# A change to a kernel

A Trainium2 kernel in raw Bass. Each change is traced through the code before it is run; then its result is given, and at the end why.

## The inputs

From the reference program:

~~~python
D_MODEL = 1024
BATCH = 1
SEQ = 512
DEPTH = 2
N_A = DEPTH // 2
N_B = DEPTH - N_A
N_VRES = max(N_A - 1, 0)
HEAD_DIM = 64
N_HEADS = D_MODEL // HEAD_DIM
D_FF = 4 * D_MODEL
DECAY_LORA = 64
AAA_LORA = 64
MV_LORA = 32
GATE_LORA = 160
Q_BLOCK = 128
N_MOD = 6
NORM_EPS = 1e-6
GN_EPS = 64e-5
L2_EPS = 1e-12
CTX_LEN = 256
GRID_W = 64
N_MIXERS = 2
EXPAND = 2
D_INNER = EXPAND * D_MODEL
MLSTM_HEADS = 4
MLSTM_HEAD_DIM = D_INNER // MLSTM_HEADS
CHUNK = 64
CONV_K = 3
FOURIER_GROUPS = 8
FOURIER_GROUP_DIM = D_INNER // FOURIER_GROUPS
N_MLSTM_LAYERS = (DEPTH + 1) // 2
N_FOURIER_LAYERS = DEPTH // 2
LAST_MLSTM = ((DEPTH - 1) // N_MIXERS) * N_MIXERS
EPS = 1e-6
H = MLSTM_HEADS
DH = MLSTM_HEAD_DIM
_drawn_inputs = setup_inputs
def setup_inputs(seed=0):
    out = dict(first_inputs(seed))
    for name, value in second_inputs(seed + 1).items():
        if name != "x":
            out[name + "_2"] = value
    return out
def setup_inputs(seed=0):
    import zlib
    import numpy as np
    out = dict(_drawn_inputs(seed))
    spreads = {}
    factors = {'rw_w1': 8.0,
     'rw_w2': 8.0,
     'rw_kk': 3.925,
     'rw_ka': 3.745,
     'rw_lnw': 4.175,
     'rw_lnb': 6.234,
     'kv_norm_g': 8.0,
     'kv_mod_b': 8.0,
     'kv_kg': 8.0,
     'fx_qg': 8.0,
     'm_conv_b_2': 2.97,
     'm_b_i_2': 8.0}
    for name, (base, spread) in spreads.items():
        noise = np.random.default_rng([zlib.crc32(name.encode()), seed]).standard_normal(out[name].shape)
        drawn = base * np.exp(spread * noise) if base else spread * noise
        out[name] = __import__('jax').numpy.asarray(drawn.astype(out[name].dtype))
    for name, factor in factors.items():
        out[name] = (out[name] * factor).astype(out[name].dtype)
    return out
~~~

## The kernel

This version passes the check below. Parts that the changes do not touch are left out, as marked.

~~~python
from contextlib import ExitStack
import numpy as np
import concourse.bass as bass
from concourse import mybir
F32 = mybir.dt.float32
F32R = mybir.dt.float32r
ACT = mybir.ActivationFunctionType
ALU = mybir.AluOpType
AX = mybir.AxisListType
ds = bass.ds
P = 128
T = 512
D = 1024
KT = D // P
# ... lines 15 to 18 left out
ET = E2 // P
CH = 64
NC = T // CH
BLK = 2048
# ... lines 23 to 29 stand in the diff
def cols(v):
    return np.ascontiguousarray(np.asarray(v).reshape(-1, P).T)
def blocks(w, width=256, kt=8):
    w = np.asarray(w)
# ... lines 34 to 43 left out
def stream(x):
    def mlp(i):
        up, down = x["mlp_up"][i], x["mlp_down"][i]
# ... lines 47 to 82 left out
    for h in range(4):
        c, after = slice(512 * h, 512 * (h + 1)), slice(512 * (h + 1), 512 * (h + 2))
        gate = np.zeros((1, P, 12, P), wif.dtype)
        for t in range(3):
            for d in range(2):
                part = wif[d, t, c].reshape(4, P, 8).transpose(1, 0, 2)
# ... lines 89 to 105 left out
def vectors(x):
# ... lines 107 to 118 left out
    pair = [cols(x[n][0]) for n in ("rw_kk", "rw_ka", "rw_rk", "rw_lnw", "rw_lnb")]
# ... lines 120 to 126 left out
    bias = np.zeros((P, 1), np.float32)
# ... lines 128 to 134 left out
def constants():
# ... lines 136 to 141 left out
    up, upi = same * (i[:, None] < i[None]), same * (i[:, None] <= i[None])
# ... lines 143 to 145 left out
    c["keep"] = np.tile(np.arange(T) % CH != 0, (P, 1))
# ... lines 147 to 160 left out
def layout(x):
    seq = stream(x)
    vec, con = vectors(x), constants()
# ... lines 164 to 173 left out
    vat, cat = {}, {}
    for table, parts in ((vat, vec), (cat, con)):
        at = 0
# ... lines 177 to 186 left out
class Engine:
    def __init__(self, book, name):
        self.book, self.name, self.latest = book, name, None
        self.made, self.took = {}, {}
    def up(self, sem):
        self.made[sem] = self.made.get(sem, 0) + 1
        self.latest = sem
        return sem, 1
# ... lines 195 to 202 left out
    def last(self):
        return self.latest, self.book.base.get(self.latest, 0) + self.made[self.latest]
    def need(self, sem, k=1):
        self.took[sem] = self.took.get(sem, 0) + k
        return sem, self.book.base.get(sem, 0) + self.took[sem]
    def again(self, sem):
        n = self.took.get(sem, 0)
        self.took[sem] = n + 1
        if isinstance(n, int) and n == 0:
            return []
        return [(sem, self.book.base.get(sem, 0) + n)]
    def loop(self, e, n, body):
        made, took, latest = dict(self.made), dict(self.took), self.latest
        body(Dry(), 0)
        dm = {s: v - made.get(s, 0) for s, v in self.made.items()}
        dt = {s: v - took.get(s, 0) for s, v in self.took.items()}
        def at(start, step, i):
            return {s: start.get(s, 0) + (i * step[s] if step[s] else 0) for s in step}
        self.latest = latest
        with e.Fori(0, n) as i:
            self.made, self.took = at(made, dm, i), at(took, dt, i)
            body(e, i)
        self.made, self.took = at(made, dm, n), at(took, dt, n)
class Book:
    def __init__(self, nc, ctx):
        self.nc, self.ctx, self.base, self.sems = nc, ctx, {}, {}
        self.engines = [Engine(self, n) for n in ("pe", "act", "dve", "pool", "sp")]
    def sem(self, name):
        if name not in self.sems:
            self.sems[name] = self.ctx.enter_context(self.nc.semaphore(name))
        return self.sems[name]
# ... lines 234 to 238 left out
def program(nc, A, out, plan, vat, cat, stop=None):
    ctx = ExitStack()
    with ctx:
        book = Book(nc, ctx)
        PE, AC, VE, GP, SP = book.engines
        sem = book.sem
        def fixed(name, shape, dt=F32):
            return ctx.enter_context(nc.sbuf_tensor(name, shape, dt))
# ... lines 247 to 253 left out
        vec = fixed("vec_sb", [P, A["vec"].shape[1]])
# ... lines 255 to 268 left out
        def tiles(name, at, n=None, dt=F32, shape=None):
            shape = shape or [P, n, T]
            words = int(np.prod(shape[1:]))
            assert at * T + words <= NT * T, (name, at, words, NT)
            if name not in named:
                named[name] = nc.alloc_sbuf_tensor_at(name, shape, dt, offset=off0 + at * 2048)
            return named[name]
        ps = ctx.enter_context(nc.psum_tensor("ps", [P, 8, 512], F32))
# ... lines 277 to 279 left out
        def C(name):
            at, width = cat[name]
            return con[:, at:at + width]
        ident, ones, head = C("ident"), C("ones"), C("head")
# ... lines 284 to 299 left out
        def settle(e):
            e.nop(nofuse=True)
# ... lines 302 to 365 left out
        acc_free = [sem(f"acc_free{b}") for b in range(NACC)]
# ... lines 367 to 425 left out
        def norm_pe(e, bank_no, n=T):
            e.wait_ge(*PE.need(sem("square_added"), KT - 1))
            e.matmul(ps[:, bank_no, :n], ones, rms[:, 1, :n], start=True, stop=True).then_inc(*PE.up(sem("square_sum")))
        def norm_act(e, src, bank_no, shift=None, n=T, hi=None):
# ... lines 430 to 434 left out
            e.activation(rms[:, 0, :n], ps[:, bank_no, :n], ACT.Sqrt, bias=C("epsn"),
                         scale=1.0 / D).then_inc(*AC.up(sem("rms")))
            if hi is not None:
                for k in range(KT):
                    e.wait_ge(*AC.need(sem("scaled")))
                    e.activation(hi(k), nt[:, k % 2, :n], ACT.Identity,
                                 bias=shift(k)).then_inc(*AC.up(sem("rounded")))
        def norm_dve(e, src, gain, shift=None, n=T, hi=None, lo=None, plain=None):
# ... lines 443 to 507 left out
                sp.dma_start(vec[:], A["vec"]).then_inc(*SP.up16(sem("vec_loaded")))
# ... lines 509 to 553 left out
        w_sb, a_sb, r_sb, k_sb, v_sb = (tiles(n, 33 + 8 * j, KT) for j, n in enumerate(
# ... lines 555 to 558 left out
        with nc.Block() as block:
# ... lines 560 to 583 left out
            def _(dve):
# ... lines 585 to 598 left out
                def hidden_low(x, lo, hi):
                    dve.wait_ge(*VE.need(sem("hid_high")))
                    dve.tensor_tensor(lo, x, hi.bitcast(F32), ALU.subtract).then_inc(*VE.up(sem("hid_ready")))
# ... lines 602 to 605 left out
                for n in range(2):
                    rr = slice(64 * n, 64 * n + 64)
# ... lines 608 to 613 left out
            def _(act):
                def high(buf, tiles_=range(KT)):
                    for k in tiles_:
                        act.wait_ge(*AC.need(sem("mixed")))
                        act.activation(buf[0][:, k], mix[:, k % 2], ACT.Copy).then_inc(*AC.up(sem("mix_high")))
                def read_out(dst, func, bias=0.0, rows=slice(0, P)):
                    b = bank()
                    act.wait_ge(*AC.need(acc_ready))
                    act.activation(dst, ps[rows, b], func, bias=bias).then_inc(*AC.up(acc_free[b]))
                def hidden(x, func, hi, rows=slice(0, P)):
                    read_out(x, func, rows=rows)
                    act.wait_ge(*AC.last())
                    act.activation(hi, x, ACT.Copy).then_inc(*AC.up(sem("hid_high")))
# ... lines 627 to 630 left out
                for n, func in enumerate((ACT.Tanh, ACT.Copy)):
                    rr = slice(64 * n, 64 * n + 64)
                    hidden(hid[rr, 0], func, hidh[rr, 0], rr)
                high(A_)
                for to, buf in ((k_sb, B_), (v_sb, A_)):
                    for k in range(KT):
# ... lines 637 to 639 left out
                        else:
                            read_out(to[:, k], ACT.Copy)
                            high(buf, (k,))
                for k in range(KT):
                    read_out(w_sb[:, k], ACT.Sigmoid, V("w0", k))
                for k in range(KT):
                    read_out(a_sb[:, k], ACT.Sigmoid, V("a0", k))
                for n in range(2):
# ... lines 648 to 659 stand in the diff
        xav = work("xav", 2, [P, 4, 2, P])
# ... lines 661 to 681 stand in the diff
            return buf[:, ds(i, 1)].rearrange("p a t -> p (a t)")
        def chunks(ap):
            return ap.rearrange("p (c t) -> p c t", t=CH)
        with nc.Block() as block:
# ... lines 686 to 717 left out
            def _(pe):
                n_act, n_dve = WKV_ACT, WKV_DVE
                def turn_of(e, i, conditions=COND_TURN):
                    ready, last, made = {}, {}, {"a": 0, "v": 0}
                    seen, wanted = {"a": 0, "v": 0}, []
                    def wait_for_wanted():
                        for to, s, tot in (("a", ev_a, n_act), ("v", ev_v, n_dve)):
                            latest = max([n for t, n in wanted if t == to] + [0])
                            if latest > seen[to]:
                                e.wait_ge(s, book.base.get(s, 0) + i * tot + latest)
                                seen[to] = latest
                        wanted.clear()
                    if not isinstance(i, int) or i:
                        e.wait_ge(ev_a, book.base.get(ev_a, 0) + i * n_act)
                        e.wait_ge(ev_v, book.base.get(ev_v, 0) + i * n_dve)
                    def unit(name, to, products, n=256, transpose=False):
                        b = wkv_bank[name]
                        if b in last:
                            wanted.append(last[b])
                        wait_for_wanted()
                        o = products(b)
                        made[to] += 1
                        ready[name] = last[b] = (to, made[to])
                        o.then_inc(*PE.up(to_act if to == "a" else to_dve))
# ... lines 742 to 761 left out
                    taken = [0]
                    def cond_block():
                        if taken[0] == conditions:
                            return
                        k = taken[0]
                        taken[0] += 1
                        e.wait_ge(*PE.need(sem("cond_summed")))
                        for j in range(2):
# ... lines 770 to 785 stand in the diff
                            return vs[:, c].rearrange("p a t -> p (a t)")
                        G = range(2)
                        for g in G:
                            mats("GB", "v", g, 512, (m(bb), arw))
                        for g in G:
                            mats("GA", "v", g, 256, (m(ar, 0), m(bb)))
                        for g in G:
                            turned("BT", "a", g, m(bb))
# ... lines 794 to 845 left out
                        yb = wkv_bank["Y", half]
# ... lines 847 to 851 left out
                        for c in range(4):
# ... lines 853 to 859 left out
                            unit(("S", half, c), "v", state)
                            yc = ps[:, yb, c * P:(c + 1) * P]
                            e.matmul(yc, fg[:, c, 1], abrb[:, c, 1], start=True, stop=False)
                            e.matmul(yc, vt[:, c], akrk[:, c, 1], start=False, stop=False)
                            o = e.matmul(yc, old, adt[:, c], start=False, stop=True)
# ... lines 865 to 891 stand in the diff
                                "p a t -> p (a t)")), ACT.Copy)
                        o.then_inc(*AC.up(sem("v_twice")))
                        for name, to in (("BT", bt), ("AT", xav), ("KT", kt), ("A2", a2), ("A2T", a2t), ("AV", xav),
                                         ("A4", ad), ("A4T", adt), ("A8", a2), ("TD", a2t), ("M", ad), ("MT", adt),
                                         ("M2", a2), ("FG", fg)):
                            for g in range(2):
                                cc = slice(2 * g, 2 * g + 2)
                                n = 512 if name == "FG" else 256
                                if name == "FG":
                                    dst = to[:, cc].rearrange("p c a t -> p (c a t)")
                                elif name == "AT":
                                    dst = to[:, cc, 0]
                                elif name == "AV":
                                    dst = to[:, cc, 1]
                                else:
                                    dst = to[:, cc].rearrange("p c t -> p (c t)")
                                src = ps[:, b[name, half, g], :n]
                                if name in ("AT", "AV"):
# ... lines 910 to 968 stand in the diff
                            return ps[:, b[name, half, g], :n]
                        def bc(z, k, n):
                            return z.rearrange("p (a n) -> p a n", a=1).broadcast_to([P, k, n])
                        def add(name, g, to, other):
                            e.wait_ge(*VE.need(to_dve))
                            taken(e.tensor_tensor(to[:, cc(g)], src(name, g).rearrange("p (c t) -> p c t", c=2),
                                                  other, ALU.add))
                        def masked(name, g, to, mask):
                            e.wait_ge(*VE.need(to_dve))
                            return e.tensor_tensor(to, src(name, g).rearrange("p (c t) -> p c t", c=2), mask, ALU.mult)
                        for g in range(2):
                            e.wait_ge(*VE.need(to_dve))
# ... lines 981 to 988 left out
                        for g in range(2):
                            e.wait_ge(*VE.need(to_dve))
# ... lines 991 to 993 left out
                        for g in range(2):
                            taken(masked("VT", g, vt[:, cc(g)], bc(head, 2, P)))
                        for name in ("P2", "P3", "P4", "Q", "T"):
                            for g in range(2):
                                add(name, g, pt, pt[:, cc(g)])
                        for g in range(2):
                            add("PHI", g, ad, bc(ident, 2, P))
                        for g in range(2):
# ... lines 1002 to 1020 stand in the diff
            n = [c for _, m, c in plan if m == name][0]
            lo, hi = part[0], part[1] or n
            q = firsts[name][1] + lo
            if hi - lo <= 2:
                for j in range(hi - lo):
                    block_of(e, q + j, 0, xhi, xlo, nk, width, **kw)
# ... lines 1027 to 1033 left out
        def add_to_x(e, gate, n=KT):
            def four(f, i):
                for j in range(4):
# ... lines 1037 to 1039 left out
                    f.scalar_tensor_tensor(xt, ps[:, b], gate(4 * i + j), xt, ALU.mult,
                                           ALU.add).then_inc(*VE.up(acc_free[b]))
# ... lines 1042 to 1044 left out
        with nc.Block() as block:
# ... lines 1046 to 1058 left out
            def _(act):
                for k in range(KT):
                    act.wait_ge(*AC.need(acc_free[k % NACC]))
                    act.activation(hh[:, k], yg[:, k % 2], ACT.Copy).then_inc(*AC.up(sem("rounded")))
                act.dma_start(x_sb[:], A["xT"]).then_inc(*AC.up16(sem("x_again")))
            @block.vector
            def _(dve):
# ... lines 1066 to 1076 left out
                chain = sem("dve")
# ... lines 1078 to 1130 left out
                            pe.wait_ge(*PE.need(sem("mid_ready"), KT))
# ... lines 1132 to 1147 left out
                                for w in AC.again(sem("mid_ready")):
# ... lines 1149 to 1168 left out
                                                ALU.subtract).then_inc(*VE.up(sem("mid_ready")))
# ... lines 1170 to 1181 left out
        with nc.Block() as block:
# ... lines 1183 to 1211 left out
            def _(dve):
                VE.skip(acc_ready, KT + 1)
                chain = sem("dve")
# ... lines 1215 to 1257 left out
        with nc.Block() as block:
            @block.tensor
            def _(pe):
# ... lines 1261 to 1263 left out
                def two_heads(e, i):
                    for j in range(2):
# ... lines 1266 to 1269 left out
                        o.then_inc(*PE.up(sem("qk_sum")))
# ... lines 1271 to 1282 left out
            def _(act):
                def two_heads(e, i):
                    for j, src in enumerate((q_sb, kk_sb)):
                        e.wait_ge(sem("qk_sum"), book.base[sem("qk_sum")] + 2 * i + j - 1)
                        settle(e)
                        e.activation(qk_sq[:, j], one_of(src, i), ACT.Square).then_inc(*AC.up(sem("qk_squared")))
                AC.loop(act, KT, two_heads)
                act.wait_ge(sem("qk_sum"), book.base[sem("qk_sum")] + 2 * KT)
                act.activation(qk_rms[:], ps[:, 5:7, :64], ACT.Sqrt, bias=C("epsn"),
                               scale=1.0 / 64).then_inc(*AC.up(sem("qk_rms")))
                for h in range(16):
                    act.wait_ge(*AC.need(acc_ready))
                    act.activation(fall[:, h], ps[:, h % 4], ACT.Copy).then_inc(*AC.up(acc_free[h % 4]))
                act.wait_ge(*AC.need(sem("qk_rows"), 2))
                act.activation(rows[:], ps[:16, 5:7], ACT.Copy).then_inc(*AC.up(sem("rows_ready")))
            @block.vector
            def _(dve):
# ... lines 1300 to 1302 left out
                dve.reciprocal(qk_rms[:], qk_rms[:]).then_inc(*VE.up(sem("qk_inverse")))
        qn, kn = tiles("qn", 24, shape=[P, T]), tiles("kn", 25, shape=[P, T])
        vp = tiles("vp", 28, shape=[P, 4, P])
        otile = tiles("otile", 29, shape=[P, T])
        sc, pr = tiles("sc", 64, 4), tiles("pr", 68, 2)
        ptr = tiles("ptr", 70, 4)
        oh, ol = tiles("oh", 48, KT, F32R), tiles("ol", 32, KT, F32R)
# ... lines 1310 to 1316 stand in the diff
        phase_start()
        scored, read, turned_read = sem("scores"), sem("scores_read"), sem("turned_read")
        with nc.Block() as block:
            @block.tensor
            def _(pe):
                def prepare(e):
                    e.wait_ge(*PE.need(sem("pair_ready")))
# ... lines 1324 to 1327 left out
                def scores(e, i, n, free=None):
                    h, t = items[n]
                    rr = slice(64 * h, 64 * h + 64)
                    if free is not None:
                        e.wait_ge(read, book.base.get(read, 0) + NI * i + free + 1)
                    e.matmul(ps[:, score_bank[n], :P * (t + 1)], qn[rr, P * t:P * t + P], kn[rr, :P * (t + 1)],
                             start=True, stop=True).then_inc(*PE.up(scored))
                def turned(e, i, n):
                    h, t = items[n]
                    e.wait_ge(*PE.need(sem("p_ready")))
                    if n >= 2:
                        e.wait_ge(turned_read, book.base.get(turned_read, 0) + NI * i + n - 1)
# ... lines 1340 to 1342 left out
                def values(e, i, h):
                    rr = slice(64 * h, 64 * h + 64)
                    if h == 0:
                        e.wait_ge(*PE.need(sem("v_copied")))
                        e.wait_ge(sem("o_gated"), book.base.get(sem("o_gated"), 0) + 2 * i)
                    e.wait_ge(turned_read, book.base.get(turned_read, 0) + NI * i + 4 * h + 4)
# ... lines 1349 to 1351 left out
                def turn_of(e, i, more=True):
                    scores(e, i, 2)
                    for n in range(NI):
                        if n + 3 < NI:
                            scores(e, i, n + 3, n)
                        elif more and n == 5:
                            prepare(e)
                        elif more:
                            scores(e, i, n - 6, n)
                        if n == 4:
                            values(e, i, 0)
                        turned(e, i, n)
                    values(e, i, 1)
# ... lines 1365 to 1370 left out
            def _(act):
                def select(e, i):
                    for h in range(2):
                        src = ident[:16, ds(2 * i + h, 1)] if not isinstance(i, int) else ident[:16, 2 * i + h:2 * i + h + 1]
                        o = e.activation(pair_sel[:, 64 * h:64 * h + 64], src.broadcast_to([16, 64]), ACT.Copy)
                    o.then_inc(*AC.up(sem("pair_ready")))
                def exp(e, n):
# ... lines 1378 to 1382 left out
                def turn_of(e, i, more=True):
                    for n, (h, t) in enumerate(items):
                        if n + 1 < NI:
                            exp(e, n + 1)
                        elif more:
                            exp(e, 0)
                        e.wait_ge(*AC.need(sem("p_turned")))
                        e.activation(ptr[:, 0:t + 1, P * t:P * t + P], ps[:, 4 + n % 2, :P * (t + 1)].rearrange(
                            "p (s t) -> p s t", t=P), ACT.Copy).then_inc(*AC.up(turned_read))
                        if n == 0:
                            e.activation(vp[:], vtok[:, :, ds(i * P, P)], ACT.Copy).then_inc(*AC.up(sem("v_copied")))
                        if n == 1 and more:
                            select(e, i + 1)
# ... lines 1396 to 1400 left out
            def _(dve):
                chain = sem("dve")
                dve.tensor_scalar(qgs[:], V("qg", 0), 0.125, None, ALU.mult).then_inc(*VE.up(chain))
                dve.wait_ge(*VE.last())
                def step(e, o, s=chain):
                    o.then_inc(*VE.up(s))
                    e.wait_ge(*VE.last())
# ... lines 1408 to 1430 left out
                def gate(e, i, h):
                    rr = slice(64 * h, 64 * h + 64)
                    e.wait_ge(*VE.need(sem("o_done")))
                    step(e, e.tensor_tensor(otile[rr], ps[rr, 6], one_of(g_sb, i)[rr], ALU.mult), sem("o_gated"))
                def turn_of(e, i, more=True):
                    for n in range(NI):
                        divide(e, n)
                        if n + 2 < NI:
                            softmax(e, i, n + 2)
                        elif more:
                            softmax(e, i + 1, n - 6)
                        if n == 5 and more:
                            prepare(e, i + 1)
                        if n == 5:
                            gate(e, i, 0)
                    gate(e, i, 1)
                    step(e, e.tensor_copy(one_of(oh, i), otile[:]))
                    step(e, e.tensor_tensor(one_of(ol, i), otile[:], one_of(oh, i).bitcast(F32), ALU.subtract))
# ... lines 1449 to 1492 left out
        for src, gain_no, shift, part, n in ((x_sb, 5, ada0[:, 0, 0:8], LAT, T), (ctx_sb, 6, ada0[:, 1, 0:8],
                                                                                   slice(0, TX), TX)):
# ... lines 1495 to 1515 left out
        HM = 4
# ... lines 1517 to 1538 left out
            def taken(what, h, n):
                return acc_taken, book.base.get(acc_taken, 0) + place[what, h, n] + 1
# ... lines 1541 to 1694 left out
                def step(o, s=None):
                    o.then_inc(*VE.up(s or sem("dve")))
                    dve.wait_ge(*VE.last())
# ... lines 1698 to 1755 left out
                def spread(i, n):
                    if n == 0 and i >= 2:
                        pe.wait_ge(*PE.need(sem("h_dev")))
                    if n >= 2 or (i == 1 and n == 0):
                        pe.wait_ge(*PE.need(sem("spread_taken"), 1 if n else 2))
                    rr = slice(32 * (n // 2), 32 * (n // 2) + 4)
                    one = ident[rr, 32 * (n // 2) + i:32 * (n // 2) + i + 1].broadcast_to([4, P])
                    pe.matmul(ps[:, 6 + n % 2], one, nrow[rr, n % 2], start=True, stop=True).then_inc(*PE.up(sem("spread")))
# ... lines 1764 to 1810 left out
                    act.wait_ge(*AC.need(sem("spread")))
# ... lines 1812 to 1868 left out
                def step(o, s=None):
                    o.then_inc(*VE.up(s or sem("dve")))
                    dve.wait_ge(*VE.last())
# ... lines 1872 to 2123 left out
def kernel(**inputs):
# ... lines 2125 to 2127 left out
    arrays, plan, vat, cat = layout(x)
    nc = bacc.Bacc("TRN2", target_bir_lowering=False, num_devices=1)
    A = {n: nc.dram_tensor(n, a.shape, F32, kind="ExternalInput").ap() for n, a in arrays.items()}
# ... lines 2131 to 2135 left out
~~~

## The check

Each version is built for the chip and then run in the instruction-level simulator with its race detector on. The run must end, and the outputs must be finite and agree with the reference within bounds. A version can fail by a data race, a semaphore race, a deadlock, NaN or inf, wrong values, a read of memory that it has not written, or a refusal by the build. The simulator fills memory that was never written with NaN and refuses most reads of bytes that still belong to an earlier tile.

## Change 1, to the kernel above

~~~diff
--- before.py
+++ after.py
@@ -23,7 +23,9 @@
 RAW, SPL = 2, 2
 COND_TURN = 12
 NACC = 4
-LAGGED = (*(f"acc_free{b}" for b in range(NACC)), "mat_by_act", "mat_by_dve", "mid_ready", "qk_sum", "qk_sum",
+LAGGED = (*(f"{n}{j}" for n in ("kk_squared", "kk_summed", "scale_used", "centred", "bonus_used", "y_summed")
+            for j in range(2)), "scale_spread",
+          *(f"acc_free{b}" for b in range(NACC)), "mat_by_act", "mat_by_dve", "mid_ready", "qk_sum", "qk_sum",
           "o_gated", "gt_used0", "gt_used1", "gt_used2", "gt_used3")
 HALF = 0.6065306597126334
 NORM_EPS, GN_EPS = 1e-6, 64e-5
@@ -648,12 +650,11 @@
                     hidden(hidg[:, n], ACT.Sigmoid, sgh[:, n])
         if stop == "proj":
             return finish_debug([w_sb, a_sb, r_sb, k_sb, v_sb])
-        w = iter([0, 1, 2, 3] + list(range(8, 33)))
+        w = iter(range(8, 33))
         def work(name, n=1, shape=None):
             at = [next(w) for _ in range(n)]
             assert at[-1] - at[0] == n - 1
             return tiles(name, at[0], n, shape=shape or [P, 4, P])
-        t1, t2, t3, t4 = (work(f"t{j}", shape=[P, T]) for j in range(1, 5))
         ar = work("ar", 2, [P, 4, 2, P])
         abrb = work("abrb", 2, [P, 4, 2, P])
         akrk = work("akrk", 2, [P, 4, 2, P])
@@ -661,21 +662,26 @@
         fg = work("fg", 2, [P, 4, 2, P])
         bb, kb, bt, kt, vt, ad, adt, aot, pt, a2, a2t = (work(n) for n in (
             "bb", "kb", "bt", "kt", "vt", "ad", "adt", "aot", "pt", "a2", "a2t"))
-        kkn, wc, yt = (work(n, shape=[P, T]) for n in ("kkn", "wc", "yt"))
         st = work("st", shape=[P, 2, P])
-        pv = fixed("pv", [P, 5])
+        wend = fixed("wend", [P, NC * KT])
+        pair_sel = fixed("pair_sel", [16, P])
+        (kraw, ksq, cum, prev), (ep, en, e3, kkn) = ([tiles(n, at + 2 * j, 2) for j, n in enumerate(names_)]
+                                                     for at, names_ in ((10, ("kraw", "ksq", "cum", "prev")),
+                                                                        (20, ("ep", "en", "e3", "kkn"))))
+        gain = tiles("gain", 0, 2)
+        inv, inv_row = tiles("inv", 2, shape=[P, 64]), tiles("inv_row", 3, shape=[16, T])
+        tb, ysq, zb = (tiles(n, at, 2) for n, at in (("tb", 30), ("ysq", 12), ("zb", 0)))
         to_act, to_dve, ev_a, ev_v = sem("mat_for_act"), sem("mat_for_dve"), sem("mat_by_act"), sem("mat_by_dve")
         vs = tiles("vs", 73, shape=[P, 4, 2, CH])
         WKV_STEPS = ("GB", "GA", "BT", "GK", "AT", "KT", "VT", "A2", "A2T", "AV", "P2", "A4", "A4T", "P3", "A8", "P4",
                      "TD", "M", "MT", "Q", "M2", "T", "FG", "PHI", "E")
         WKV_DVE_STEPS = ("GB", "GA", "GK", "VT", "P2", "P3", "P4", "Q", "T", "PHI", "E")
-        WKV_ACT = 2 * (2 * (len(WKV_STEPS) - len(WKV_DVE_STEPS)) + 1) + 2
-        WKV_DVE = 2 * (2 * len(WKV_DVE_STEPS) + 4) + 2
-        wkv_order = ["norm", "bonus"]
+        WKV_ACT = 2 * (2 * (len(WKV_STEPS) - len(WKV_DVE_STEPS)) + 1)
+        WKV_DVE = 2 * (2 * len(WKV_DVE_STEPS) + 4)
+        wkv_order = []
         for half in range(2):
             wkv_order += [(n, half, g) for n in WKV_STEPS for g in range(2)] + [("Y", half)]
             wkv_order += [("S", half, c) for c in range(4)]
-        wkv_order += ["mean", "var"]
         wkv_bank = {n: j % 7 for j, n in enumerate(wkv_order)}
         phase_start()
         def tile_of(buf, i):
@@ -770,16 +776,11 @@
                             o = e.matmul(ps[:, 7, ds(i * 2 * COND_TURN + 2 * k + j, 1)], csum[:, k, j * P:(j + 1) * P],
                                          ones[:, 0:1], start=True, stop=True)
                         o.then_inc(*PE.up(sem("cond_taken")))
-                    def headsum(name, to, src):
-                        unit(name, to, lambda b: e.matmul(ps[:, b], head, src[:], start=True, stop=True))
-                    e.wait_ge(*PE.need(sem("kk_squared")))
-                    headsum("norm", "a", t1)
-                    e.wait_ge(*PE.need(sem("rk_ready")))
-                    headsum("bonus", "v", t2)
                     def m(buf, part=None):
                         return (lambda c: buf[:, c]) if part is None else (lambda c: buf[:, c, part])
                     for half in range(2):
                         e.wait_ge(*PE.need(sem("bd_ready")))
+                        e.wait_ge(*PE.need(sem("kb_ready")))
                         def arw(c):
                             return ar[:, c].rearrange("p a t -> p (a t)")
                         def vdup(c):
@@ -865,27 +866,60 @@
                         o.then_inc(*PE.up(to_act))
                         made["a"] += 1
                         last[yb] = ("a", made["a"])
-                    wanted.append(last[yb])
-                    headsum("mean", "v", yt)
-                    e.wait_ge(*PE.need(sem("y_squared")))
-                    headsum("var", "a", t1)
                     assert made == {"a": n_act, "v": n_dve}, made
+                def head_squares(e, i, j, src, bank_no, s):
+                    for t in range(4):
+                        o = e.matmul(ps[:, bank_no, ds(2 * (2 * i + j) + 16 * t, 2)], src[:, j, P * t:P * t + P],
+                                     head[:, 0:P:64], start=True, stop=True)
+                    o.then_inc(*PE.up(s))
+                def inverse_rows():
+                    pe.wait_ge(*PE.need(sem("inverse")))
+                    for t in range(4):
+                        o = pe.transpose(ps[:16, 6, P * t:P * t + P], inv[:, 16 * t:16 * t + 16], ident)
+                    o.then_inc(*PE.up(sem("rows_turned")))
+                def spread(e, j):
+                    e.wait_ge(*PE.need(sem("pair_ready")))
+                    for w_ in PE.again(sem(f"scale_used{j}")):
+                        e.wait_ge(*w_)
+                    e.matmul(ps[:, j], pair_sel[:], inv_row[:], start=True, stop=True).then_inc(*PE.up(sem("scale_spread")))
+                def kk_sums(e, i):
+                    for j in range(2):
+                        e.wait_ge(*PE.need(sem(f"kk_squared{j}")))
+                        head_squares(e, i, j, ksq, 5, sem(f"kk_summed{j}"))
+                PE.loop(pe, KT // 2, kk_sums)
+                inverse_rows()
+                PE.loop(pe, KT // 2, lambda e, i: (spread(e, 0), spread(e, 1)))
                 PE.loop(pe, KT - 1, turn_of)
                 turn_of(pe, KT - 1, conditions=0)
+                pe.wait_ge(ev_a, book.base.get(ev_a, 0) + KT * WKV_ACT)
+                pe.wait_ge(ev_v, book.base.get(ev_v, 0) + KT * WKV_DVE)
+                def y_sums(e, i):
+                    for j in range(2):
+                        for w_ in PE.again(sem(f"centred{j}")):
+                            e.wait_ge(*w_)
+                        e.matmul(ps[:, j], head, tile_of(w_sb, 2 * i + j), start=True,
+                                 stop=True).then_inc(*PE.up(sem("mean_ready")))
+                    for j in range(2):
+                        e.wait_ge(*PE.need(sem("rk_ready")))
+                        for w_ in PE.again(sem(f"bonus_used{j}")):
+                            e.wait_ge(*w_)
+                        e.matmul(ps[:, 2 + j], head, tb[:, j], start=True, stop=True).then_inc(*PE.up(sem("bonus_ready")))
+                    for j in range(2):
+                        e.wait_ge(*PE.need(sem("y_squared")))
+                        head_squares(e, i, j, ysq, 5, sem(f"y_summed{j}"))
+                PE.loop(pe, KT // 2, y_sums)
+                inverse_rows()
+                PE.loop(pe, KT // 2, lambda e, i: (spread(e, 0), spread(e, 1)))
             @block.scalar
             def _(act):
-                def copy(e, to, bank_no, n=256, func=ACT.Copy, own=ev_a, **kw):
-                    e.wait_ge(*AC.need(to_act))
-                    e.activation(to, ps[:, bank_no, :n], func, **kw).then_inc(*AC.up(own))
-                def turn_of(e, i):
+                def diagonal_k(e, i, half):
+                    for h in range(2):
+                        rr = slice(64 * h, 64 * h + 64)
+                        settle(e)
+                        o = e.activation(kb[rr, :, rr], chunks(tile_of(k_sb, i)[rr, 256 * half:256 * half + 256]), ACT.Copy)
+                    o.then_inc(*AC.up(sem("kb_ready")))
+                def turn_of(e, i, more=True):
                     b = wkv_bank
-                    e.wait_ge(*AC.need(sem("kr_ready")))
-                    e.activation(t1[:], kkn[:], ACT.Square).then_inc(*AC.up(sem("kk_squared")))
-                    copy(e, t1[:], b["norm"], T, ACT.Sqrt)
-                    e.wait_ge(*AC.need(sem("cum_ready")))
-                    e.activation(wc[:], t4[:], ACT.Exp).then_inc(*AC.up(sem("exp")))
-                    e.activation(t4[:], t4[:], ACT.Exp, scale=-1.0).then_inc(*AC.up(sem("exp")))
-                    e.activation(t3[:], t3[:], ACT.Exp).then_inc(*AC.up(sem("exp")))
                     for half in range(2):
                         for a in range(2):
                             o = e.activation(vs[:, :, a], chunks(v_sb[:, ds(i, 1), half * 256:half * 256 + 256].rearrange(
@@ -910,59 +944,130 @@
                                     src = src.rearrange("p (c t) -> p c t", c=2)
                                 e.wait_ge(*AC.need(to_act))
                                 e.activation(dst, src, ACT.Copy).then_inc(*AC.up(ev_a))
+                        if half == 0 or more:
+                            diagonal_k(e, i + half, 1 - half)
                         e.wait_ge(*AC.need(to_act))
+                        settle(e)
                         for h in range(2):
-                            o = e.activation(chunks(yt[64 * h:64 * h + 64, half * 256:(half + 1) * 256]),
+                            o = e.activation(chunks(tile_of(w_sb, i)[64 * h:64 * h + 64, half * 256:(half + 1) * 256]),
                                              ps[64 * h:64 * h + 64, b["Y", half]].rearrange(
                                                  "p (c t) -> p c t", c=4)[:, :, 64 * h:64 * h + 64], ACT.Copy)
                         o.then_inc(*AC.up(ev_a))
-                    e.wait_ge(ev_v, book.base.get(ev_v, 0) + i * WKV_DVE + WKV_DVE)
-                    e.activation(t1[:], yt[:], ACT.Square).then_inc(*AC.up(sem("y_squared")))
-                    copy(e, t2[:], b["var"], T, ACT.Sqrt, bias=C("epsg"), scale=1.0 / 64)
-                AC.loop(act, KT, turn_of)
+                def select(e, i, j):
+                    e.wait_ge(sem("scale_spread"), book.base[sem("scale_spread")] + uses[0] + 2 * i + j)
+                    settle(e)
+                    for h in range(2):
+                        o = e.activation(pair_sel[:, 64 * h:64 * h + 64],
+                                         ident[:16, ds(4 * i + 2 * j + h, 1)].broadcast_to([16, 64]), ACT.Copy)
+                    o.then_inc(*AC.up(sem("pair_ready")))
+                def inverse_rows(s, eps):
+                    act.wait_ge(*s)
+                    act.activation(inv[:], ps[:, 5, :64], ACT.Sqrt, **eps).then_inc(*AC.up(sem("norms")))
+                    act.wait_ge(*AC.need(sem("rows_turned")))
+                    act.activation(inv_row[:], ps[:16, 6], ACT.Copy).then_inc(*AC.up(sem("none")))
+                    act.wait_ge(*AC.last())
+                def all_of(s):
+                    return s, book.base.get(s, 0) + KT // 2
+                uses = [0]
+                def kk_squares(e, i):
+                    for j in range(2):
+                        e.wait_ge(*AC.need(sem("kk_raw")))
+                        for w_ in AC.again(sem(f"kk_summed{j}")):
+                            e.wait_ge(*w_)
+                        e.activation(ksq[:, j], kraw[:, j], ACT.Square).then_inc(*AC.up(sem(f"kk_squared{j}")))
+                AC.loop(act, KT // 2, kk_squares)
+                act.wait_ge(*all_of(sem("kk_summed0")))
+                inverse_rows(all_of(sem("kk_summed1")), {})
+                def factors(e, i):
+                    for j in range(2):
+                        select(e, i, j)
+                        e.wait_ge(*AC.need(sem("cum_ready")))
+                        for to, src, f in ((ep, cum, -HALF), (en, cum, HALF), (e3, prev, -HALF)):
+                            e.activation(to[:, j], src[:, j], ACT.Exp, scale=f).then_inc(*AC.up(sem("exp")))
+                AC.loop(act, KT // 2, factors)
+                act.wait_ge(*AC.need(sem("diagonals_clear")))
+                diagonal_k(act, 0, 0)
+                AC.loop(act, KT - 1, turn_of)
+                turn_of(act, KT - 1, more=False)
+                def y_squares(e, i):
+                    for j in range(2):
+                        e.wait_ge(*AC.need(sem(f"centred{j}")))
+                        for w_ in AC.again(sem(f"y_summed{j}")):
+                            e.wait_ge(*w_)
+                        settle(e)
+                        e.activation(ysq[:, j], tile_of(w_sb, 2 * i + j), ACT.Square).then_inc(*AC.up(sem("y_squared")))
+                AC.loop(act, KT // 2, y_squares)
+                act.wait_ge(*all_of(sem("y_summed0")))
+                inverse_rows(all_of(sem("y_summed1")), {"bias": C("epsg"), "scale": 1.0 / 64})
+                uses[0] = KT
+                AC.loop(act, KT // 2, lambda e, i: (select(e, i, 0), select(e, i, 1)))
             @block.vector
             def _(dve):
                 chain = sem("dve")
-                for buf in (ar[:], bb[:], kb[:]):
-                    dve.memset(buf, 0.0).then_inc(*VE.up(chain))
-                def turn_of(e, i):
+                at = vat["pair"][0]
+                def pv(i, n):
+                    return vec[:, ds(i * 5 + at + n, 1)]
+                def own(e):
+                    e.wait_ge(*VE.last())
+                def inverse(eps):
+                    dve.wait_ge(*VE.need(sem("norms")))
+                    if eps:
+                        dve.tensor_scalar(inv[:], inv[:], 1e-12, None, ALU.max).then_inc(*VE.up(chain))
+                        dve.wait_ge(*VE.last())
+                    dve.reciprocal(inv[:], inv[:]).then_inc(*VE.up(sem("inverse")))
+                def kk_raw(e, i):
+                    for j in range(2):
+                        for w_ in VE.again(sem(f"kk_squared{j}")):
+                            e.wait_ge(*w_)
+                        e.tensor_scalar(kraw[:, j], tile_of(k_sb, 2 * i + j), pv(2 * i + j, 0), None,
+                                        ALU.mult).then_inc(*VE.up(sem("kk_raw")))
+                VE.loop(dve, KT // 2, kk_raw)
+                inverse(True)
+                def products(e, i):
+                    for j in range(2):
+                        wx = tile_of(w_sb, 2 * i + j)
+                        e.tensor_tensor_scan(cum[:, j], C("keep"), wx, 0.0, ALU.mult, ALU.add).then_inc(*VE.up(chain))
+                        own(e)
+                        e.tensor_tensor(prev[:, j], cum[:, j], wx, ALU.subtract).then_inc(*VE.up(sem("cum_ready")))
+                    for j in range(2):
+                        g = 2 * i + j
+                        kx, rx, wx, ax = (tile_of(z, g) for z in (k_sb, r_sb, w_sb, a_sb))
+                        e.wait_ge(*VE.need(sem("scale_spread")))
+                        e.scalar_tensor_tensor(kkn[:, j], kx, pv(g, 0), ps[:, j], ALU.mult,
+                                               ALU.mult).then_inc(*VE.up(sem(f"scale_used{j}")))
+                        e.tensor_scalar(gain[:, j], ax, -1.0, pv(g, 1), ALU.add, ALU.mult).then_inc(*VE.up(chain))
+                        own(e)
+                        e.scalar_tensor_tensor(kx, gain[:, j], 1.0, kx, ALU.add, ALU.mult).then_inc(*VE.up(chain))
+                        e.tensor_tensor(ax, kkn[:, j], ax, ALU.mult).then_inc(*VE.up(chain))
+                        e.wait_ge(*VE.need(sem("exp"), 3))
+                        e.tensor_copy(wend[:, ds(NC * g, NC)], ep[:, j, CH - 1::CH]).then_inc(*VE.up(chain))
+                        e.scalar_tensor_tensor(wx, kkn[:, j], -1.0, e3[:, j], ALU.mult, ALU.mult).then_inc(*VE.up(chain))
+                        e.tensor_tensor(rx, rx, ep[:, j], ALU.mult).then_inc(*VE.up(chain))
+                        own(e)
+                        e.tensor_tensor(ax, ax, en[:, j], ALU.mult).then_inc(*VE.up(chain))
+                        e.tensor_tensor(kx, kx, en[:, j], ALU.mult).then_inc(*VE.up(chain))
+                        own(e)
+                VE.loop(dve, KT // 2, products)
+                for buf in (ar, bb, kb):
+                    dve.memset(buf[:], 0.0).then_inc(*VE.up(sem("diagonals_clear") if buf is kb else chain))
+                dve.wait_ge(*VE.last())
+                def diagonal(e, i, half, n):
+                    h, what = n % 2, n // 2
+                    rr = slice(64 * h, 64 * h + 64)
+                    src = chunks(tile_of((w_sb, r_sb, a_sb)[what], i)[rr, 256 * half:256 * half + 256])
+                    dst = bb[rr, :, rr] if what == 2 else ar[rr, :, what, rr]
+                    e.tensor_copy(dst, src).then_inc(*VE.up(sem("bd_ready") if n == 5 else chain))
+                for n in range(6):
+                    diagonal(dve, 0, 0, n)
+                def turn_of(e, i, more=True):
                     b = wkv_bank
-                    kx, rx, vx, wx, ax = (tile_of(z, i) for z in (k_sb, r_sb, v_sb, w_sb, a_sb))
                     def step(o, s=chain):
                         o.then_inc(*VE.up(s))
                         e.wait_ge(*VE.last())
                     def taken(o):
                         o.then_inc(*VE.up(ev_v))
-                    at = vat["pair"][0]
-                    step(e.tensor_copy(pv[:], vec[:, ds(i * 5 + at, 5)]))
                     e.memset(st[:, 0], 0.0).then_inc(*VE.up(chain))
-                    e.tensor_scalar(kkn[:], kx, pv[:, 0:1], None, ALU.mult).then_inc(*VE.up(sem("kr_ready")))
-                    e.tensor_scalar(t3[:], wx, -HALF, None, ALU.mult).then_inc(*VE.up(chain))
-                    step(e.tensor_scalar(t2[:], ax, -1.0, pv[:, 1:2], ALU.add, ALU.mult))
-                    e.tensor_tensor_scan(t4[:], C("keep"), t3[:], 0.0, ALU.mult, ALU.add).then_inc(*VE.up(chain))
-                    step(e.scalar_tensor_tensor(kx, t2[:], 1.0, kx, ALU.add, ALU.mult))
-                    e.tensor_tensor(t3[:], t4[:], t3[:], ALU.subtract).then_inc(*VE.up(sem("cum_ready")))
-                    e.scalar_tensor_tensor(t2[:], rx, pv[:, 2:3], kx, ALU.mult,
-                                           ALU.mult).then_inc(*VE.up(sem("rk_ready")))
-                    e.wait_ge(ev_a, book.base.get(ev_a, 0) + i * WKV_ACT + 1)
-                    step(e.tensor_scalar(t1[:], t1[:], 1e-12, None, ALU.max))
-                    step(e.reciprocal(t1[:], t1[:]))
-                    step(e.tensor_tensor(kkn[:], kkn[:], t1[:], ALU.mult))
-                    step(e.tensor_tensor(ax, kkn[:], ax, ALU.mult))
-                    e.wait_ge(*VE.need(to_dve))
-                    taken(e.tensor_tensor(wx, ps[:, b["bonus"]], vx, ALU.mult))
-                    e.wait_ge(*VE.need(sem("exp"), 3))
                     for half in range(2):
-                        for h in range(2):
-                            rr, tc = slice(64 * h, 64 * h + 64), slice(256 * half, 256 * half + 256)
-                            def part(z):
-                                return chunks(z[rr, tc])
-                            e.scalar_tensor_tensor(ar[rr, :, 0, rr], part(kkn[:]), -1.0, part(t3[:]), ALU.mult,
-                                                   ALU.mult)
-                            e.tensor_tensor(ar[rr, :, 1, rr], part(rx), part(wc[:]), ALU.mult)
-                            e.tensor_tensor(bb[rr, :, rr], part(ax), part(t4[:]), ALU.mult)
-                            o = e.tensor_tensor(kb[rr, :, rr], part(kx), part(t4[:]), ALU.mult)
-                        o.then_inc(*VE.up(sem("bd_ready")))
                         def cc(g):
                             return slice(2 * g, 2 * g + 2)
                         def src(name, g, n=256):
@@ -1002,19 +1107,45 @@
                             add("E", g, adt, ar[:, cc(g), 1])
                         for c in range(4):
                             e.wait_ge(*VE.need(to_dve))
-                            tl = (4 * half + c) * CH + CH - 1
-                            taken(e.tensor_scalar(st[:, (c + 1) % 2], ps[:, b["S", half, c], :P], wc[:, tl:tl + 1],
-                                                  None, ALU.mult))
-                    e.wait_ge(*VE.need(to_dve))
-                    e.scalar_tensor_tensor(yt[:], ps[:, b["mean"]], -1.0 / 64, yt[:], ALU.mult,
-                                           ALU.add).then_inc(*VE.up(ev_v))
-                    e.wait_ge(*VE.last())
-                    e.wait_ge(ev_a, book.base.get(ev_a, 0) + i * WKV_ACT + WKV_ACT)
-                    step(e.reciprocal(t2[:], t2[:]))
-                    step(e.tensor_tensor(yt[:], yt[:], t2[:], ALU.mult))
-                    step(e.tensor_scalar(yt[:], yt[:], pv[:, 3:4], pv[:, 4:5], ALU.mult, ALU.add))
-                    step(e.tensor_tensor(rx, yt[:], wx, ALU.add))
-                VE.loop(dve, KT, turn_of)
+                            taken(e.tensor_scalar(st[:, (c + 1) % 2], ps[:, b["S", half, c], :P],
+                                                  wend[:, ds(NC * i + 4 * half + c, 1)], None, ALU.mult))
+                            if c < 3 and (half == 0 or more):
+                                diagonal(e, i + half, 1 - half, 2 * c)
+                                diagonal(e, i + half, 1 - half, 2 * c + 1)
+                        own(e)
+                VE.loop(dve, KT - 1, turn_of)
+                turn_of(dve, KT - 1, more=False)
+                def centre(e, i):
+                    for j in range(2):
+                        rx, kx = (tile_of(z, 2 * i + j) for z in (r_sb, k_sb))
+                        e.scalar_tensor_tensor(tb[:, j], rx, pv(2 * i + j, 2), kx, ALU.mult,
+                                               ALU.mult).then_inc(*VE.up(sem("rk_ready")))
+                    for j in range(2):
+                        yx = tile_of(w_sb, 2 * i + j)
+                        e.wait_ge(*VE.need(sem("mean_ready")))
+                        e.scalar_tensor_tensor(yx, ps[:, j], -1.0 / 64, yx, ALU.mult,
+                                               ALU.add).then_inc(*VE.up(sem(f"centred{j}")))
+                    for j in range(2):
+                        vx = tile_of(v_sb, 2 * i + j)
+                        e.wait_ge(*VE.need(sem("bonus_ready")))
+                        e.tensor_tensor(vx, ps[:, 2 + j], vx, ALU.mult).then_inc(*VE.up(sem(f"bonus_used{j}")))
+                VE.loop(dve, KT // 2, centre)
+                inverse(False)
+                def finish(e, i):
+                    for j in range(2):
+                        e.wait_ge(*VE.need(sem("scale_spread")))
+                        e.tensor_tensor(zb[:, j], tile_of(w_sb, 2 * i + j), ps[:, j],
+                                        ALU.mult).then_inc(*VE.up(sem(f"scale_used{j}")))
+                    own(e)
+                    for j in range(2):
+                        e.tensor_scalar(zb[:, j], zb[:, j], pv(2 * i + j, 3), pv(2 * i + j, 4), ALU.mult,
+                                        ALU.add).then_inc(*VE.up(chain))
+                    own(e)
+                    for j in range(2):
+                        e.tensor_tensor(tile_of(r_sb, 2 * i + j), zb[:, j], tile_of(v_sb, 2 * i + j),
+                                        ALU.add).then_inc(*VE.up(chain))
+                    own(e)
+                VE.loop(dve, KT // 2, finish)
         if stop == "wkv":
             return finish_debug([r_sb])
         def linear(e, name, xhi, xlo, part=(0, None), nk=8, width=256, **kw):
@@ -1310,7 +1441,6 @@
         sm = fixed("sm", [P, 4, 3])
         qgs = fixed("qgs", [P, 1])
         ftp = fixed("ftp", [P, 4, 2])
-        pair_sel = fixed("pair_sel", [16, P])
         items = [(h, t) for h in range(2) for t in range(4)]
         NI = len(items)
         score_bank = [0, 1, 2, 0, 1, 2, 0, 1]
~~~

### Trace

1. Hunks in order.
 - `LAGGED` gains twelve per-parity semaphores and `scale_spread`.
 - Work slots start at 8; `t1`..`t4`, `yt`, `wc`, `pv` go. New: `wend`, earlier `pair_sel`, and aliases at slots 0-3, 10-17, 20-27, 12-13, 30-31. `WKV_ACT`, `WKV_DVE`, `wkv_order` shrink.
 - PE: `norm`, `bonus`, `mean`, `var` leave the turn. Loops `kk_sums`, `spread`, `y_sums` use banks 0-3 and 5, `inverse_rows` bank 6; `kb_ready` wait added.
 - ACT: squares, `select`, `inverse_rows`, `factors`, `diagonal_k`; Y goes to `w_sb`.
 - DVE: loops `kk_raw`, `products`, `centre`, `finish`; `diagonal` runs between the state steps.
 - The later `pair_sel` allocation is removed.

2. Slots. `ar` 8-9, `abrb` 10-11, `akrk` 12-13, `xav` 14-15, `fg` 16-17, `bb` 18, `kb` 19, `bt` 20 through `a2t` 28, `st` 29. The aliases `kraw`..`prev` fill 10-17 and `ep`..`kkn` fill 20-27, so neither touches `ar`, `bb`, `kb`. `tb` 30-31 is unshared. `w_sb` starts at 33. The printed fixed tensors grow 256 - 20 bytes; no total can be formed.

3. Counts. 25 steps, 11 on DVE: ACT 2*(2*14+1) = 58, and the ACT list has 14 names by two groups plus Y. DVE 2*(22+4) = 52. The assert on `made` agrees. Orders: 55 per half; Y banks are 50%7=1 and 105%7=0, S banks 2-5 and 1-4, so Y never shares a bank with an open state product. Bank 7 stays with the conditions.

4. What of `again` in loops? For symbolic i, `n` is not an int, so trip 0 waits for base+0. The doubled `qk_sum` and `base + 2*i + j - 1` suggest priming through `LAGGED`; its code is left out. Every semaphore passed to `again` in the new code (`kk_squared`, `kk_summed`, `scale_used`, `centred`, `bonus_used`, `y_summed`) is in the list, as is `scale_spread`, indexed with `book.base[...]`. Consistent.

5. First loop. DVE writes `kraw[:, j]` after `kk_squared{j}` reaches base+i; ACT writes `ksq[:, j]` after `kk_summed{j}` reaches base+i; PE takes `kk_squared{j}`. Trip 0 free, trip 3 waits for 3: each reuse is covered. `head_squares` writes columns 2*(2i+j)+16t, from 0 to 63 of bank 5. Each is a lone `start=True` product; the Trainium skill's PSUM page says the flag clears bits, not data, so earlier columns survive. ACT reads bank 5 after both sums reach base+4, so no bank collision.

6. Inverse. ACT Sqrt to `inv`, `norms`; DVE max, own wait, reciprocal, `inverse`; PE transposes four [128,16] pieces to `ps[:16, 6]`; ACT copies to `inv_row` and waits for itself before `pair_ready`. Row 2g+h is selected by column 4i+2j+h, g=2i+j. Correct heads.

7. Could `spread` and `factors` deadlock? ACT select(0,0) waits base; PE spreads into bank 0; DVE issues both `cum_ready` before its first `scale_spread` wait. ACT select(0,1) needs base+1, given by the first spread. Trip i+1 needs `scale_used{j}` at base+i+1, given by `kkn` of trip i. The second loop starts at took=4 with `scale_used` at 4, and `uses[0]=8` matches eight spreads. No cycle.

8. `products` hazards. `cum[:, j]` is rewritten after `exp` of the previous trip, so ACT has read it. `ep`, `en`, `e3` are rewritten after the next `cum_ready`, and DVE closes each j with `own(e)`. The skill's VectorE page warns that a same-engine read after write is unsafe without a wait: `gain` is waited for before `kx`, and this in-order wait covers `kkn` too; `ax` and `kx` are covered by the `own` after `rx`. `kkn` has one PSUM operand, which is legal.

9. Are register-indexed scalars legal in `pv(i, n)` and `wend[:, ds(...)]`? `add_to_x` already hands `gate(4 * i + j)` inside a loop as a scalar; its definition is left out, though, so this is support and not proof. `vec` was loaded under that name; `wend` is filled, eight columns per g, before any turn.

10. Algebra. `w_sb` becomes -kkn*e3, `r_sb` r*ep, `a_sb` kkn*a*en, `k_sb` k*en: exactly the old diagonal contents. `tb` multiplies r*ep by k*en; cum is at most 64, so exponents stay within about 38.8, finite in fp32, and the product returns r*k up to table error.

11. Diagonals ahead of time. `bd_ready`: 1 + 2*7 + 1 = 16; `kb_ready` likewise; PE takes two of each in eight turns. Does DVE overwrite `ar` or `bb` while PE reads them? DVE has waited for `("S", half, 0)`, after every G, transpose, PHI and E product on PE; the skill says matmuls complete in program order. The printed Y products read `fg`, `abrb`, `akrk`, `vt`, `adt`, `st`; `state` is left out. DVE's own read of `ar` for E is earlier on its queue, and is ordered before the overwrite if PE waits for it on `ev_v` before S c=0, in lines left out.

12. `kb` is rewritten by ACT after its FG wait; GK and KT are earlier on PE. PHI and E products follow FG and are left out; products that contract over tokens have the transposes `bt`, `kt` at hand. No printed read of `kb` follows.

13. Y written to `w_sb`: turn i, half 0 columns 0-255, while DVE may copy columns 256-511 of the same tile for half 1. Disjoint bytes; each half's own copy precedes `bd_ready`, PE, then ACT's `to_act`. For half 1, DVE reads tile i+1. Closed.

14. `st`: memset of `st[:, 0]` follows DVE's wait for S c=3, which PE issues after Y c=2, the last reader of slot 0; the new `own(e)` covers the write after write.

15. Tail. PE waits for 8*58 and 8*52, so all Y and all bank readers are done. Banks 0-1 are freed by `centred{j}`, 2-3 by `bonus_used{j}`; `tb` is rewritten after both `bonus_ready` of the trip. `ysq` on old `akrk` follows PE. `v_sb` is overwritten after ACT's last `vs` copy. In `finish`, each stage is followed by `own(e)`, and `v_sb` and the centred `w_sb` are ordered through `inverse`, PE and `scale_spread`. The sum uses bias `epsg` and scale 1/64, as before.

16. `pair_sel` in attention keeps its name and shape; `pair_ready` is 16 made and 16 taken here, so the later count stays even. `tiles` returns an old tensor for a repeated name; whether left-out lines use `cum` or `gain` cannot be seen.

17. Weighing: no printed line gives a fault. The riskiest access is the early rewrite of `ar`/`bb`/`kb`, closed by the S c=0 and FG waits with PE's program order. Remaining risk lies in the left-out state products, priming code, names and space. The forecast is a pass.

Verdict before the run: it passes the check (chance of passing: 77 in 100).

### Result

The version passed the check.

## Why change 1 passed

A near version failed with a data race:

~~~text
RaceCondition: Single-core race (core 0)
WRITE(tb_1694) without proper synchronization with prior op READ(abrb_1667) which is PE instruction #3043, but this WRITE is only synchronized with PE instructions through #3042.
Prior Instruction I-3751 :  PE Matmult out=[dt.float32@ps_set+384:[[4096, 128], [1, 128]]] in=[dt.float32@abrb_1667_set+896:[[1024, 128], [1, 128]], dt.float32@fg_1670_set+896:[[1024, 128], [1, 128]]] start_tensor_calc=True stop_tensor_calc=False tile_size=(128, 128) tile_position=(0, 0) 
[cut]
~~~

From that version to this one:

~~~diff
--- before.py
+++ after.py
@@ -671,5 +671,5 @@
         gain = tiles("gain", 0, 2)
         inv, inv_row = tiles("inv", 2, shape=[P, 64]), tiles("inv_row", 3, shape=[16, T])
-        tb, ysq, zb = (tiles(n, 10 + 2 * j, 2) for j, n in enumerate(("tb", "ysq", "zb")))
+        tb, ysq, zb = (tiles(n, at, 2) for n, at in (("tb", 30), ("ysq", 12), ("zb", 0)))
         to_act, to_dve, ev_a, ev_v = sem("mat_for_act"), sem("mat_for_dve"), sem("mat_by_act"), sem("mat_by_dve")
         vs = tiles("vs", 73, shape=[P, 4, 2, CH])
~~~

The place that could most easily have broken is the first DVE write of the tail: `e.scalar_tensor_tensor(tb[:, j], rx, pv(2 * i + j, 2), kx, ALU.mult,` in `centre`. Nothing there waits for the last Y product. DVE's last wait on PE in the turn is `to_dve` for `("S", 1, 3)`, and PE issues the three Y products of c=3 after that unit. PE's own waits on `ev_a` and `ev_v` in the tail hold back PE, not DVE.

What keeps the write right is its address. `("tb", 30)` puts it in slots 30-31; `work` gives out 8 to 29, ending with `st`, so no printed WKV operand lies there.

The near version put `tb` at 10-11, the slots of `abrb`. Its message names exactly this pair: the matmul reads `abrb` at offset 896 = 3*256 + 128, which is `abrb[:, 3, 1]`, into `ps` column 384 = 3*128 of bank 0, the bank of `("Y", 1)`. DVE was synchronized only through #3042, likely the last S product, one before the read #3043. The rule comes from the message and the code: waiting for one PE instruction does not cover a later one.

The trace in hindsight. The forecast was right. Step 2 decided it with "`tb` 30-31 is unshared", true of every printed name, yet no step tested the first `tb` write against the last Y products; step 15 covered only its rewriting. Recounted, 58, 52, the Y banks 1 and 0, and the 16 of `bd_ready` all hold. No step of it fails.

Steps 4, 9, 11, 12, 14 and 16 leaned on left-out lines or a guess: the priming, the definition of `gate`, `state`, the PHI and E products, `old`, and reused names. The pass settles for the simulator the register-indexed scalars, the priming, the space and the unseen readers of `kb`; it settles nothing about the chip.

To carry over. When scratch for a new phase is laid over operands of the phase before, compare the last wait of each writing engine with the last read of the old tenant: products issued after the awaited PE instruction are not covered, however close they stand.
